# A change to a kernel

A Trainium2 kernel in raw Bass. Each change is traced through the code before it is run; then its result is given, and at the end why.

## The inputs

From the reference program:

~~~python
D_MODEL = 1024
BATCH = 1
SEQ = 512
DEPTH = 1
MEM_LEN = 256
HEAD_DIM = 64
CHUNK = 128
A_GROUPS = 4
A_WIDTH = D_MODEL // 2
A_GROUP_W = A_WIDTH // A_GROUPS
SWA_HEADS = 4
SWA_KV_HEADS = 2
SWA_WIDTH = SWA_HEADS * HEAD_DIM
SWA_KV_WIDTH = SWA_KV_HEADS * HEAD_DIM
WINDOW = 128
MEM_HEADS = 4
MEM_WIDTH = MEM_HEADS * HEAD_DIM
MIX_WIDTH = A_WIDTH + SWA_WIDTH + MEM_WIDTH
IN_WIDTH = 2 * A_WIDTH + SWA_WIDTH + 2 * SWA_KV_WIDTH + MEM_WIDTH + MIX_WIDTH
N_BUCKETS = 32
MAX_DISTANCE = 128
EPS = 1e-6
NEG = -1e30
CHUNK_2 = 64
Q_BLOCK = 128
N_HEADS = 16
N_KV_HEADS = 4
ROPE_DIM = HEAD_DIM // 4
ROPE_THETA = 500000.0
IDX_HEADS = 8
IDX_DIM = 64
TOPK_MAX = 256
SSD_D_INNER = 2 * D_MODEL
SSD_HEAD_DIM = 64
SSD_HEADS = SSD_D_INNER // SSD_HEAD_DIM
SSD_GROUPS = 4
SSD_STATE = 128
SSD_CONV = 4
SSD_XBC = SSD_D_INNER + 2 * SSD_GROUPS * SSD_STATE
N_EXPERT_GROUPS = 4
EXPERTS_PER_GROUP = 8
EXPERT_TOPK = 2
EXPERT_HIDDEN = 256
Q_W = N_HEADS * HEAD_DIM
IN_PROJ_W = sum(SPLITS)
def setup_inputs(seed=0):
    out = dict(first_inputs(seed))
    for name, value in second_inputs(seed + 1).items():
        if name != "x":
            out[name + "_2"] = value
    return out
def setup_inputs(seed=0):
    import zlib
    import numpy as np
    out = dict(_drawn_inputs(seed))
    spreads = {}
    factors = {'mem_norm_g': 4.134,
     'v_norm_b': 4.674,
     'attn_sinks': 4.891,
     'attn_norm_2': 2.69,
     'q_norm_2': 8.0,
     'k_norm_2': 7.108,
     'idx_k_norm_2': 5.445,
     'conv_b_2': 2.752,
     'ssd_norm_2': 3.827,
     'ffn_norm_2': 2.819,
     'b_route_group_2': 4.547,
     'b_route_expert_2': 5.974,
     'd_skip_2': 2.997}
    for name, (base, spread) in spreads.items():
        noise = np.random.default_rng([zlib.crc32(name.encode()), seed]).standard_normal(out[name].shape)
        drawn = base * np.exp(spread * noise) if base else spread * noise
        out[name] = __import__('jax').numpy.asarray(drawn.astype(out[name].dtype))
    for name, factor in factors.items():
        out[name] = (out[name] * factor).astype(out[name].dtype)
    return out
~~~

## The kernel

This version passes the check below. Parts that the changes do not touch are left out, as marked.

~~~python
from contextlib import ExitStack
import numpy as np
import concourse.bass as bass
from concourse import mybir
F32 = mybir.dt.float32
F32R = mybir.dt.float32r
ALU = mybir.AluOpType
ACT = mybir.ActivationFunctionType
AX = mybir.AxisListType
P = 128
S = 512
D = 1024
TT = S // P
KC = D // P
HALF = KC // 2
# ... lines 16 to 18 left out
HD = 64
# ... lines 20 to 41 left out
class Turns:
# ... lines 43 to 51 left out
    def whole(self, turn):
        if turn > 2:
            self.eng.wait_ge(self.free[(turn - 1) % 2], BANKS * ((turn - 1) // 2))
    def bank(self, m, turn):
        if turn > 2:
            self.eng.wait_ge(self.free[(turn - 1) % 2], BANKS * ((turn - 1) // 2 - 1) + m + 1)
# ... lines 58 to 122 left out
def program(nc, d, out):
# ... lines 124 to 132 left out
    with ExitStack() as ctx:
# ... lines 134 to 159 left out
        ps = [ctx.enter_context(nc.psum_tensor(f"ps{i}", [P, 4, 512], F32)) for i in range(2)]
# ... lines 161 to 173 left out
        def at(name, kib, shape, dt=F32):
# ... lines 175 to 180 left out
        stage = at("stage", 150, [P, 2, HALF, 512])
        w_hi, w_lo = at("w_hi", 166, [P, 2, HALF, 512], F32R), at("w_lo", 182, [P, 2, HALF, 512], F32R)
# ... lines 183 to 240 left out
        sz = [at(f"sz{g}", k, [P, TT, 512]) for g, k in enumerate((64, 48, 56, 88.25))]
        both = at("both", 64, [P, 4, 512])
        junk3 = at("junk3", 96.25, [P, 512])
        hT = [at(f"hT{i}", k, [P, HALF, S]) for i, k in enumerate((166, 182))]
# ... lines 245 to 260 left out
        w_gu = [at(f"w_gu{i}", k, [P, 2, KC, HID]) for i, k in enumerate((22, 46, 70, 94, 118, 142))]
        w_dn = [at(f"w_dn{i}", k, [P, 2, D]) for i, k in enumerate((38, 62, 86, 110, 134, 158))]
        xg = [at(f"xg{i}", k, [P, D]) for i, k in enumerate((190, 194, 182))]
        yg = [at(f"yg{i}", k, [P, D]) for i, k in enumerate((166, 170, 174))]
# ... lines 265 to 276 left out
        w_in_sem = [sem("w_even_in"), sem("w_odd_in")]
        w_split, hi_made = sem("w_split"), sem("hi_made")
# ... lines 279 to 371 left out
        for half in range(2):
# ... lines 373 to 376 left out
        def _(sp):
            tiles = [0]
            def tile(parts):
# ... lines 380 to 382 left out
                for dst, src in parts(stage[:, n % 2]):
                    sp.dma_start(dst, src).then_inc(w_in_sem[n % 2], 16)
# ... lines 385 to 406 left out
            for h in range(2):
                rows = slice(512 * h, 512 * (h + 1))
# ... lines 409 to 459 left out
                sp.dma_start(w_dn[b][:], e_down[e].rearrange("(p f) n -> p f n", p=P)).then_inc(dn_in[b // 2], 16)
            sp.wait_ge(lo_ready, LO_CHUNKS)
            for e in range(4):
                gate_up(e, e)
                down(e, e)
            sp.wait_ge(tile_ready, 2 * TT)
            gate_up(4, 4)
            down(4, 4)
            for t in range(TT):
                sp.wait_ge(tile_rows, t + 1)
                sp.dma_start(rows_dram[P * t:P * (t + 1), :], xn2[:, t, :]).then_inc(rows_saved, 16)
            for i in range(2):
                sp.wait_ge(xg_in[i], 16)
            gate_up(5, 5)
            down(5, 5)
            for s in range(AHEAD, STEPS):
                if spills(s):
                    continue
                i = pair_of(s)
                if i == 5:
                    sp.wait_ge(rt_step, 3)
                    sp.dma_start(share_dram.rearrange("(p a) o -> p (a o)", a=2 * TT), share[:].rearrange("p k t -> p (k t)")).then_inc(share_saved, 16)
                sp.wait_ge(gu_done, s - 2)
                for h in range(2):
                    gate_up(2 * i + h, buffers(s)[h])
                sp.wait_ge(dn_done, s - 2)
                for h in range(2):
                    down(2 * i + h, buffers(s)[h])
            sp.wait_ge(slots_set, 32)
            for s in range(LAST[0] - 3, LAST[0]):
                sp.wait_ge(y_out[s % 3], 16 * (s // 3 + 1))
            sp.wait_ge(dn_done, LAST[0])
            for t in range(TT):
                for k in range(2):
                    sp.dma_start(back[:, TT * k + t, :], y_dram[S * k + P * t:S * k + P * (t + 1), :]).then_inc(back_in[t], 16)
            for n, (c, t) in enumerate(OUT_ORDER):
                sp.wait_ge(out_ready, n + 1)
                half = slice(512 * c, 512 * (c + 1))
                sp.dma_start(out[0, P * t:P * (t + 1), half], xres[:, t, half]).then_inc(out_done, 16)
            sp.wait_ge(out_done, 16 * 2 * TT)
        @block.tensor
        def _(pe):
            turns = Turns(pe, turn_full, turn_free)
            tile = [0, 0]
            def parts(t, *ix):
                return t[0][ix], t[1][ix]
            x_parts, w_parts, ya_parts = (hi, lo), (w_hi, w_lo), (yah, yal)
            everything = slice(None)
            def weights():
                b = tile[0] % 2
                pe.wait_ge(w_split, tile[1] + tile[0] + 1)
                tile[0] += 1
                return b
            def half_ends(last, half):
                last.then_inc(w_used if half == 0 else turn_full, 1)
            def bank_ends(turn, last):
                pieces.setdefault(turn, chunks_done[0])
                chunks_done[0] += 1
                last.then_inc(bank_full, 1)
            def job(banks=None):
                s = turns.take(banks)
                job_ends.append(turns.k)
                return s, turns.k
            def features(*args, **kinds):
                for _ in feature_chunks(*args, **kinds):
                    pass
            def feature_chunks(x=x_parts, chunks=4, n=S, more=None, ready=None, banks=None):
                s, turn = job(banks)
                for half in range(2):
                    b = weights()
                    for m in range(chunks):
                        if half == 0 and m in (banks or ()):
                            turns.bank(m, turn)
                        for k in range(HALF):
                            if ready is not None and m == 0:
                                pe.wait_ge(lo_ready, ready + HALF * half + k + 1)
                            w = parts(w_parts, everything, b, k)
                            w = tuple(a[:, P * m:P * (m + 1)] for a in w)
                            last = matmul3(pe, ps[s][:, m, 0:n], w, parts(x, everything, HALF * half + k, slice(0, n)),
                                           half == 0 and k == 0, half == 1 and k == HALF - 1)
                        if m < chunks - 1:
                            if half == 1 and not more:
                                bank_ends(turn, last)
                            yield
                    if more:
                        last = more(s, b, half)
                    half_ends(last, half)
                    yield
            def tokens(*args, **kinds):
                for _ in token_chunks(*args, **kinds):
                    pass
            def token_chunks(x=x_parts, n=512, tiles=range(TT), ready=None, banks=None):
                s, turn = job(banks)
                for half in range(2):
                    b = weights()
                    for t in tiles:
                        if half == 0 and t in (banks or ()):
                            turns.bank(t, turn)
                        for k in range(HALF):
                            if ready is not None and t == 0 and HALF * half + k >= ready[0]:
                                pe.wait_ge(lo_ready, ready[1] + HALF * half + k + 1)
                            last = matmul3(pe, ps[s][:, t, 0:n],
                                           parts(x, everything, HALF * half + k, slice(P * t, P * (t + 1))),
                                           parts(w_parts, everything, b, k, slice(0, n)),
                                           half == 0 and k == 0, half == 1 and k == HALF - 1)
                        if t < TT - 1:
                            if half == 1:
                                bank_ends(turn, last)
                            yield
                    half_ends(last, half)
                    yield
            def tokens_by_tile():
                s, _ = job()
                for half in range(2):
                    b = weights()
                    for t in range(TT):
                        for k in range(HALF):
                            last = matmul3(pe, ps[s][:, t, :], parts(x_parts, everything, HALF * half + k, slice(P * t, P * (t + 1))),
                                           parts(w_parts, everything, b, k, slice(0, 512)),
                                           half == 0 and k == 0, half == 1 and k == HALF - 1)
                        if half == 1 and t < TT - 1:
                            last.then_inc(wo_tile, 1)
                    half_ends(last, half)
            def idle(place, times):
                for _ in range(times):
# ... lines 585 to 608 left out
            def turn_tiles(unit, base):
                sets = [turns.take(), None]
                def turn(t, i):
# ... lines 612 to 616 left out
                turn(0, 0)
                sets[1] = turns.take()
                turn(0, 1)
                for t in range(1, TT):
                    pe.wait_ge(unit_ready, base + t + 1)
                    for i in range(2):
                        last = turn(t, i)
# ... lines 624 to 636 left out
            def mem_values(s, b, half):
                for t in range(2):
                    for k in range(HALF):
                        last = matmul3(pe, ps[s][:, 2 + t, 0:MEM],
                                       parts(x_parts, everything, HALF * half + k, slice(P * t, P * (t + 1))),
                                       parts(w_parts, everything, b, k, slice(256, 512)),
                                       half == 0 and k == 0, half == 1 and k == HALF - 1)
                return last
            features(chunks=2, n=MEM, more=mem_values, ready=0, banks=())
# ... lines 646 to 648 left out
            features(ready=KC, banks=())
# ... lines 650 to 656 left out
            features()
            features(chunks=2)
# ... lines 659 to 674 left out
            features()
            def attention(batches, scores, values, nkb, pr, pT, base, inputs, beside=None, deep=1, den=None):
# ... lines 677 to 692 left out
                for i in range(1, batches + 2):
# ... lines 694 to 708 left out
                    if 0 <= b < batches:
# ... lines 710 to 729 left out
                        for h in range(0 if den else 4):
                            lanes = slice(HD * (h % 2), HD * (h % 2 + 1))
                            last = pe.matmul(p_r[lanes, P * (h // 2):P * (h // 2 + 1)], sm[:, 5, b % 4, h:h + 1].broadcast_to([P, HD]),
# ... lines 733 to 740 left out
            def scores1(b, s):
                n = b % 4
                for h in range(4):
                    lanes = slice(HD * (h % 2), HD * (h % 2 + 1))
                    if b < 4:
                        q, k = qT1[lanes, h // 2, P * n:P * (n + 1)], kT1[h // 2][lanes, P * max(n - 1, 0):P * (n + 1)]
                    else:
                        q, k = mqT[lanes, h // 2, P * n:P * (n + 1)], mkT[lanes, h // 2, :]
# ... lines 749 to 770 left out
            for half in range(2):
                b = weights()
                for k in range(HALF):
                    pe.wait_ge(lo_ready, 2 * KC + HALF + HALF * half + k + 1)
                    last = matmul3(pe, ps[s][0:SMALL, 0, :], parts((ws_hi, ws_lo), everything, b, k),
                                   parts(x_parts, everything, HALF * half + k, everything), half == 0 and k == 0, half == 1 and k == HALF - 1)
# ... lines 777 to 793 left out
            pe.wait_ge(iq_rows, 2)
            for t in range(TT):
                last = pe.transpose(ps[s][:, t, 0:P], ikt[:, t, :], ident[:])
            last.then_inc(turn_full, 1)
            for _ in chunks:
                pass
            pe.wait_ge(iqT_ready, 2)
            for n in range(1, TT):
                for h4 in range(1 if n == 1 else 2):
                    s = turns.take(ALL if h4 else None)
                    for h in range(8 if n == 1 else 4):
                        i = 4 * h4 + h
                        lanes = slice(HD * (i % 2), HD * (i % 2 + 1))
                        place = ps[s][:, 2 * (h % 2) + h // 4, 256 * (h // 2 % 2):256 * (h // 2 % 2 + 1)] if n == 1 else ps[s][:, h, 0:P * (n + 1)]
                        if h4:
                            turns.bank(h, turns.k)
                        last = pe.matmul(place, iqT[lanes, i // 2, P * n:P * (n + 1)],
                                         ikT[lanes, 0:P * (n + 1)], start=True, stop=True)
                    last.then_inc(turn_full, 1)
                if n < TT - 1:
                    tokens(banks=ALL)
            features(banks=ALL)
            pe.wait_ge(k_rows, 1)
            s = turns.take()
            for c in range(2):
                for t in range(TT):
                    last = pe.transpose(ps[s][:, c, P * t:P * (t + 1)], kvt[:, t, P * c:P * (c + 1)], ident[:])
            last.then_inc(turn_full, 1)
            features(banks=ALL)
            features()
            pe.wait_ge(q_rows, 1)
            turn_rows(lambda t, c: qt[:, t, P * c:P * (c + 1)])
            def scores2(b, s):
                n, g = query_block(b), b % 4
                for h in range(4):
                    lanes = slice(HD * (h % 2), HD * (h % 2 + 1))
                    last = pe.matmul(s[h][:, 0:P * (n + 1)], qT2[lanes, 2 * g + h // 2, P * n:P * (n + 1)],
                                     kT2[g // 2][lanes, g % 2, 0:P * (n + 1)], start=True, stop=True)
                return last
            def values2(b, c, out):
                n, g = query_block(b), b % 4
                for kb in range(n + 1):
                    for odd in range(2):
                        last = pe.matmul(out[HD * odd:HD * (odd + 1), P * c:P * (c + 1)],
                                         kvt[:, kb, 256 + HD * g:256 + HD * (g + 1)], pT2[:, 2 * c + odd, P * kb:P * (kb + 1)],
                                         start=(kb == 0), stop=(kb == n))
                return last
            attention(16, scores2, values2, lambda b: query_block(b) + 1, lambda b: pr2[:, b % 2], lambda b: pT2, 8, inputs2, feature_chunks, den=den2)
            pe.wait_ge(yah_ready, 16)
            pe.wait_ge(yal_ready, 16)
            features(ya_parts)
            features(ya_parts)
            def turn_back(n):
                pe.wait_ge(xs_ready, n)
                s = turns.take()
                src = bT if n == 1 else xsT[(n - 3) % 2]
                for t in range(TT):
                    for c in range(4):
                        last = pe.transpose(ps[s][:, t, P * c:P * (c + 1)], src[:, c, P * t:P * (t + 1)], ident[:])
                last.then_inc(turn_full, 1)
            features()
            turn_back(1)
            features()
            for j in range(3):
                features()
                turn_back(3 + j)
            pe.wait_ge(dt_step, 3)
            s = turns.take()
            for c in range(TT):
                pe.matmul(ps[s][:, 0, 64 * c:64 * c + 32], tri[:], dts[:, 1, c, :], start=True, stop=True)
                pe.matmul(ps[s][:, 0, 64 * c + 32:64 * c + 64], ones[:], dts[:, 1, c, :], start=True, stop=True)
            for c in range(TT):
                for q in range(4):
                    last = pe.matmul(ps[s][32 * q:32 * (q + 1), 1, P * c:P * (c + 1)], dts[:, 1, c, :], tri[:], start=True, stop=True)
            last.then_inc(turn_full, 1)
            tokens()
            turn_back(6)
            def products(c):
                tok = slice(P * c, P * (c + 1))
                s = turns.take(ALL)
                turns.bank(0, turns.k)
                for g in range(4):
                    last = pe.matmul(ps[s][:, 0, P * g:P * (g + 1)], bT[:, g, tok], cT[:, g, tok], start=True, stop=True)
                last.then_inc(turn_full, 1)
            def spread(c, half):
                s = turns.take(ALL)
                for b in range(4):
                    turns.bank(b, turns.k)
                    rows = slice(64 * (b % 2), 64 * (b % 2 + 1))
                    pe.matmul(ps[s][:, b, :].rearrange("p (h l) -> p h l", h=4), block_r[rows, :], bc(later_r[rows, :], 1, 4), start=True, stop=False)
                for j in range(4):
                    for b in range(4):
                        rows = slice(32 * b, 32 * (b + 1))
                        pick = 32 * b + 16 * half + 4 * b + j
                        last = pe.matmul(ps[s][:, b, P * j:P * (j + 1)], ident[rows, pick:pick + 1].broadcast_to([32, P]),
                                         acs_rows[rows, P * c:P * (c + 1)], start=False, stop=(j == 3))
                last.then_inc(turn_full, 1)
            products(0)
            pe.wait_ge(acs_copied, 1)
            pe.wait_ge(acs_ready, 1)
            for c in range(TT):
                tok = slice(P * c, P * (c + 1))
                for half in range(2):
                    spread(c, half)
                if c > 0:
                    pe.wait_ge(st_ready, c)
                    s = turns.take(ALL)
                    for g in range(4):
                        turns.bank(g, turns.k)
                        last = pe.matmul(ps[s][:, g, :], cT[:, g, tok], state[:, 512 * g:512 * (g + 1)], start=True, stop=True)
                    last.then_inc(turn_full, 1)
                tokens(n=256, banks=ALL)
                s = turns.take()
                for h in range(32):
                    if h % 8 == 0:
                        pe.wait_ge(m_ready, 4 * c + h // 8 + 1)
                    for l in (slice(0, HD), slice(HD, P)):
                        last = pe.matmul(ps[s][l, h // 8, HD * (h % 8):HD * (h % 8 + 1)], decay[:, h, l], xtok[:, c, HD * h:HD * (h + 1)],
                                         start=True, stop=True)
                last.then_inc(turn_full, 1)
                if c < TT - 1:
                    products(c + 1)
                    if c == TT - 2:
                        pe.drain().then_inc(bT_done, 1)
                    pe.wait_ge(xe_ready, c + 1)
# ... lines 919 to 927 left out
            for r in range(2):
# ... lines 929 to 931 left out
                features(ready=(3 + r) * KC + HALF, banks=())
                features()
# ... lines 934 to 939 left out
            s, _ = job()
            for half in range(2):
                b = weights()
                for t in range(TT):
# ... lines 944 to 946 left out
                    for k in range(HALF):
                        last = matmul3(pe, ps[s][:, t, :], parts(x_parts, everything, HALF * half + k, slice(P * t, P * (t + 1))),
                                       parts(w_parts, everything, b, k, slice(0, 512)),
# ... lines 950 to 952 left out
                half_ends(last, half)
# ... lines 954 to 958 left out
            for t in range(TT):
# ... lines 960 to 962 left out
                for k in range(KC):
                    for half in range(2):
                        tok = slice(P * t + HD * half, P * t + HD * (half + 1))
# ... lines 966 to 985 left out
            halves = (slice(0, CAP), slice(CAP, P))
# ... lines 987 to 1033 left out
                last.then_inc(dn_done, 1)
            def place(j, c, t):
                for y in (yh[j], yl[j]):
                    last = pe.matmul(p_out(c, t), place_r[j][:, t, :], y[:, c, :], start=(j == 0 and y is yh[0]), stop=(j == 1 and y is yl[1]))
                if j == 1:
                    last.then_inc(out_full, 1)
            pe.wait_ge(table_ready, 1)
            for a in range(4):
                at_a = slice(QUARTER * a, QUARTER * (a + 1))
                for g in range(4):
                    last = pe.matmul(p_part[at_a, g, :], ident[:, QUARTER * g:QUARTER * (g + 1)], tabf[:, 0, 0:PAIRS], start=True, stop=True)
            last.then_inc(part_made, 1)
            idle(ps[1][:, 2, 0:P], 20)
            turn_slot(0)
            idle(ps[1][:, 2, 0:P], 8)
            for s in range(STEPS):
                pe.wait_ge(xT_ready, s + 1)
                if s > 0:
                    pe.wait_ge(act_ready, s)
                project(s)
                if s == 0:
                    turn_slot(1)
                    pe.wait_ge(rt_step, 4)
                    for i in range(2 * TT):
                        last = pe.matmul(p_over, hot_r[:, i, :], over_c[:, i, :], start=(i == 0), stop=(i == 2 * TT - 1))
                    last.then_inc(over_made, 1)
                if s > 0:
                    down(s - 1)
                    if spills(s + 2):
                        turn_slot(s + 2)
                pe.wait_ge(act_ready, s + 1)
                if s == HALF_STEP:
                    last = pe.transpose(p_act[:, 0:P], act[:, 0:P], ident[:])
                else:
                    for f in range(2):
                        last = pe.transpose(p_act[:, P * f:P * (f + 1)], act[:, f:HID:2], ident[:])
                last.then_inc(act_turned, 1)
            down(STEPS - 1)
            pe.wait_ge(placing, 3)
            for c, t in OUT_ORDER[0:6]:
                place(0, c, t)
            pe.wait_ge(placing, 4)
            for c, t in OUT_ORDER[0:4]:
                place(1, c, t)
            pe.wait_ge(placing, 5)
            for c, t in OUT_ORDER[4:6]:
                place(1, c, t)
            for c, t in OUT_ORDER[6:8]:
                for j in range(2):
                    place(j, c, t)
        @block.gpsimd
        def _(pool):
            def split(b, n, hi=w_hi, lo=w_lo):
                for k in range(HALF):
                    nc.gpsimd.tensor_copy(hi[:, b, k, 0:n], stage[:, b, k, 0:n])
                pool.drain()
                for k in range(HALF):
                    last = nc.gpsimd.tensor_tensor(lo[:, b, k, 0:n], stage[:, b, k, 0:n], hi[:, b, k, 0:n].bitcast(F32), ALU.subtract)
                last.then_inc(w_split, 1)
            def low_halves():
                for b in range(2):
                    for k in range(HALF):
                        pool.wait_ge(hi_made, HALF * (b + 1) + k + 1)
                        last = nc.gpsimd.tensor_tensor(w_lo[:, b, k], stage[:, b, k], w_hi[:, b, k].bitcast(F32), ALU.subtract)
                    last.then_inc(w_split, 1)
            def split_job(i, n=512, before=0):
                for b in range(2):
                    pool.wait_ge(w_in_sem[b], 32 * i + 32)
                    if b == 0:
                        pool.wait_ge(w_used, i - before)
                    else:
                        pool.wait_ge(turn_full, job_ends[i - before - 1])
                    split(b, n)
            pool.wait_ge(w_in_sem[0], 32)
            for k in range(HALF):
                nc.gpsimd.tensor_copy(w_hi[:, 0, k], stage[:, 0, k]).then_inc(hi_made, 1)
            pool.wait_ge(w_in_sem[1], 32)
            for k in range(HALF):
                nc.gpsimd.tensor_copy(w_hi[:, 1, k], stage[:, 1, k])
            pool.drain()
            pool.wait_ge(w_split, 1)
            for k in range(HALF):
                last = nc.gpsimd.tensor_tensor(w_lo[:, 1, k], stage[:, 1, k], w_hi[:, 1, k].bitcast(F32), ALU.subtract)
            last.then_inc(w_split, 1)
            for i in range(1, JOB_SMALL):
                split_job(i, 256 if i == JOB_MQ else 512)
                if i == JOB_MQ + 3:
                    pool.wait_ge(ya_ready, 1)
                    for c in range(HALF):
                        nc.gpsimd.tensor_copy(hi[:, c], yT[:, c])
                    pool.drain()
                    for c in range(HALF):
                        last = nc.gpsimd.tensor_tensor(lo[:, c], yT[:, c], hi[:, c].bitcast(F32), ALU.subtract)
                    last.then_inc(ya_split, 1)
            pool.wait_ge(v_normed, 1)
            for b in range(2):
                pool.wait_ge(w_in_sem[b], 32 * JOB_SMALL + 32)
                split(b, SMALL, ws_hi, ws_lo)
            for i in range(JOB_SMALL + 1, JOBS):
                if i == JOB_SMALL + 1:
                    pool.wait_ge(tile_ready, TT)
                if i == JOB_LAST_Z:
                    low_halves()
                else:
                    split_job(i, 256 if JOB_Z <= i < JOB_Z + 4 else 512, before=1)
            pool.wait_ge(turn_full, job_ends[JOBS - 2])
            for b in (0, 1):
                nc.gpsimd.memset(xg[b][:], 0.0)
            pool.wait_ge(hot_made, 1)
            by_pair = hot[:].rearrange("p k t (q o) -> p (k t) q o", o=2)
            pair = rt[:, 4:6].rearrange("p a t n -> p (a t n)")[:, 0:2 * TT * PAIRS].rearrange("p (i q) -> p i q", q=PAIRS)
            nc.gpsimd.tensor_tensor(pair, by_pair[:, :, :, 0], by_pair[:, :, :, 1], ALU.add)
            pool.drain()
            nc.gpsimd.tensor_tensor(hot_c[:], pair, bc(token[:], 2, PAIRS), ALU.mult).then_inc(pairs_made, 1)
            pool.wait_ge(rt_step, 1)
            nc.gpsimd.memset(xg[2][:], 0.0)
            def gather(s):
                q = pair_of(s)
                if not whole(s):
                    quarters = rows_dram.rearrange("s (a n) -> (s a) n", a=4)
                    for g in range(4):
                        nc.gpsimd.indirect_dma_start(xg[s % 3][:, HID * g:HID * (g + 1)], None, quarters,
                                                     bass.IndirectOffsetOnAxis(ap=part_u[:, g, q:q + 1], axis=0),
                                                     bounds_check=4 * S - 1, oob_is_err=False).then_inc(xg_in[s % 3], 16)
                    return
                nc.gpsimd.indirect_dma_start(xg[s % 3][:], None, rows_dram, bass.IndirectOffsetOnAxis(ap=row_u[:, q:q + 1], axis=0),
                                             bounds_check=S - 1, oob_is_err=False).then_inc(xg_in[s % 3], 16)
            def slots(o):
                return (0,) if o == OVER_PAIRS - 1 else (0, 1)
            def overflow_gate_up(s):
                o = pair_of(s) - PAIRS
                for h in slots(o):
                    where = bass.IndirectOffsetOnAxis(ap=over_u[:, 2 * o + h:2 * o + h + 1], axis=0)
                    for c, w in ((0, e_gate), (1, e_up)):
                        nc.gpsimd.indirect_dma_start(w_gu[buffers(s)[h]][:, c].rearrange("p k n -> p (k n)"), None,
                                                     w.rearrange("e (p k) n -> (e p) (k n)", p=P), where,
                                                     bounds_check=N_EXP * P - 1, oob_is_err=False).then_inc(spill_gu_in[s % 3], 16)
            def overflow_down(s):
                o = pair_of(s) - PAIRS
                for h in slots(o):
                    where = bass.IndirectOffsetOnAxis(ap=over_u[:, 2 * o + h:2 * o + h + 1], axis=0)
                    nc.gpsimd.indirect_dma_start(w_dn[buffers(s)[h]][:].rearrange("p f n -> p (f n)"), None,
# ... lines 1176 to 1208 left out
                    pool.wait_ge(zero_set, 1)
                    for q in (pair_of(t) for t in LAST):
                        nc.gpsimd.indirect_dma_start(y_dram, bass.IndirectOffsetOnAxis(ap=out_u[:, q:q + 1], axis=0), zero[:], None,
                                                     bounds_check=2 * S - 1, oob_is_err=False).then_inc(slots_set, 16)
                if s == 10:
                    pool.wait_ge(share_saved, 16)
                    for j in range(2):
                        nc.gpsimd.indirect_dma_start(slot_share[:, j:j + 1], None, share_dram,
                                                     bass.IndirectOffsetOnAxis(ap=share_u[:, j:j + 1], axis=0),
                                                     bounds_check=2 * S - 1, oob_is_err=False).then_inc(slots_set, 16)
        @block.scalar
        def _(act_eng):
            A = act_eng
            turns = Turns(A, turn_full, turn_free)
            A.dma_start(*params[0]).then_inc(ident_in, 16)
            for dst, src in params[2::2]:
                A.dma_start(dst, src).then_inc(par_in, 16)
            def norm(rows, n, junk, k):
                for t in range(n):
                    A.activation(junk, rows(t), ACT.Square, accum_out=st[:, 0, k + t:k + t + 1])
                    A.drain()
                A.drain()
                A.activation(st[:, 1, k:k + n], st[:, 0, k:k + n], ACT.Sqrt, scale=1.0 / D, bias=st[:, 9, 0:1]).then_inc(rms_ready, 1)
            def high_parts(name, first=0, n=S, chunks=KC):
                for c0 in range(0, chunks, 4):
                    s = turns.see()
                    for c in range(4):
                        A.activation(hi[:, c0 + c, 0:n], ps[s][:, c, 0:n], ACT.Copy, scale=gain(name, first + c0 + c))\
                            .then_inc(hi_ready, 1)
            def by_bank(one, done=None):
                turn, s = turns.k + 1, turns.next_set()
                if turn not in pieces:
                    turns.see()
                for m in range(BANKS):
                    if turn in pieces and m < BANKS - 1:
                        A.wait_ge(bank_full, pieces[turn] + m + 1)
                    elif turn in pieces:
                        turns.see()
                    last = one(m, ps[s][:, m, :])
                    if m < BANKS - 1:
                        last.then_inc(turn_free[s], 1)
                if done:
                    last.then_inc(done, 1)
                    A.drain().then_inc(turn_free[s], 1)
                else:
                    last.then_inc(turn_free[s], 1)
            def softmax(b, base, width, src, dst, factors=None):
                k = b % 4
                A.wait_ge(max_ready, base + b + 1)
                for h in range(4):
                    last = A.activation(dst[:, h, 0:width], src[h][:, 0:width], ACT.Exp, bias=sm[:, 2, k, h:h + 1],
                                        scale=factors[:, h:h + 1] if factors is not None else 1.0, accum_out=sm[:, 1, k, h:h + 1])
                last.then_inc(exp_ready, 1)
            def norm_tile(t, junk, k, base):
                A.wait_ge(tile_ready, base + t + 1)
                A.activation(junk, xres[:, t, :], ACT.Square, accum_out=st[:, 0, k + t:k + t + 1])
                A.drain()
                A.activation(st[:, 1, k + t:k + t + 1], st[:, 0, k + t:k + t + 1], ACT.Sqrt, scale=1.0 / D, bias=st[:, 9, 0:1]).then_inc(root_ready, 1)
            A.wait_ge(setup_done, 1)
            A.activation(st[:, 9, 1:2], st[:, 9, 0:1], ACT.Sqrt)
            A.wait_ge(mem_in, 16)
            norm(lambda t: memb[:, t, :], 2, yT[:, 6:8, :].rearrange("p c n -> p (c n)"), 0)
            A.wait_ge(setup_done, 2)
            turns.skip()
            high_parts("mem", n=MEM)
            A.wait_ge(x_in, 16)
            norm(lambda t: xres[:, t, :], TT, yT[:, 6:8, :].rearrange("p c n -> p (c n)"), 4)
            A.wait_ge(recip_ready, 1)
            for t in range(2):
                last = A.activation(xn[:, t, :], xres[:, t, :], ACT.Copy, scale=st[:, 2, 4 + t:5 + t])
            last.then_inc(x_act, 1)
            s = turns.see()
            A.activation(mkT[:], ps[s][:, 0:2, 0:MEM], ACT.Copy)
            A.activation(mv[:], ps[s][:, 2:4, 0:MEM], ACT.Copy).then_inc(mkv_ready, 1)
            A.drain().then_inc(turn_free[s], BANKS)
            high_parts("pre")
            for dst, src in more_params[:REL_PARAMS]:
                A.dma_start(dst, src).then_inc(rel_in, 16)
            for dst, src in more_params[REL_PARAMS:]:
                A.dma_start(dst, src).then_inc(more_in, 16)
            def queries_of_first(m, p):
                if m < 2:
                    return A.activation(qT1[:, m, :], p, ACT.Copy, scale=HD ** -0.5)
                if m == 3:
                    return A.activation(svT[:], p, ACT.Copy)
                for g in range(2):
                    for odd in range(2):
                        last = A.activation(kT1[g][HD * odd:HD * (odd + 1)], p[HD * g:HD * (g + 1)], ACT.Copy)
                return last
            by_bank(queries_of_first, svT_ready)
            turns.skip()
            s = turns.see()
            A.activation(vt[:], ps[s][:], ACT.Gelu_apprx_tanh).then_inc(v_ready, 1)
            A.drain().then_inc(turn_free[s], BANKS)
            A.wait_ge(v_ready, 2)
            A.activation(st[:, 4, 0:16], st[:, 3, 0:16], ACT.Sqrt, scale=1.0 / P, bias=st[:, 9, 0:1]).then_inc(rms_ready, 1)
            s = turns.see()
            A.activation(uT[:], ps[s][:], ACT.Gelu_apprx_tanh).then_inc(u_ready, 1)
            A.drain().then_inc(turn_free[s], BANKS)
            s = turns.see()
            A.activation(mqT[:], ps[s][:, 0:2, :], ACT.Copy, scale=HD ** -0.5).then_inc(qkv1_ready, 2)
            A.drain().then_inc(turn_free[s], BANKS)
            turns.skip(2)
            s = turns.see()
            A.activation(zT[:, 0:4, :], ps[s][:], ACT.Silu).then_inc(z1_ready, 1)
            A.drain().then_inc(turn_free[s], BANKS)
            def turned_probabilities(b, base, width, dst):
                p_t = p_views[HOME[base]][1]
                A.wait_ge(t_full, 2 * (base + b) + 2)
                A.activation(dst[:, 2:4, 0:width], p_t[:, :, 0:width], ACT.Copy).then_inc(pT_ready[1], 1)
            def shares(b, base, dst):
                p_r = p_views[HOME[base]][3]
                A.wait_ge(r_full, base + b + 1)
                n = dst.shape[1]
                if b >= n:
                    A.wait_ge(y_made, base + b - n + 1)
                A.activation(dst[:, b % n, :], p_r[:, 0:256], ACT.Copy).then_inc(share_ready, 1)
            for i in range(8 + 1):
                if i < 4:
                    softmax(i, 0, P + 1 if i == 0 else 257, [pr1[:, i % 2, h] for h in range(4)], pr1[:, i % 2])
                elif i < 8:
                    softmax(i, 0, 256, scores_of(i, 0), pr1[:, i % 2])
                    A.drain().then_inc(s_free, 1)
                if i == 1:
                    by_bank(lambda m, p: A.activation(zT[:, 4 + m, :], p, ACT.Copy))
# ... lines 1334 to 1339 left out
            for j in (4, 6):
                A.wait_ge(y1_gated, j // 2 - 1)
                A.activation(hi[:, j:j + 2, :], yT[:, j:j + 2, :], ACT.Copy).then_inc(hi_ready, 2)
            for c in range(1):
# ... lines 1344 to 1347 left out
                A.activation(xn[:, :, 0:512], ps[s][:], ACT.Copy).then_inc(wo_ready, 1)
# ... lines 1349 to 1365 left out
            A.activation(small[:], ps[s][0:SMALL, 0, :], ACT.Copy).then_inc(small_turned, 1)
            A.drain().then_inc(turn_free[s], BANKS)
            s = turns.see()
            A.activation(iqt[:, 1:TT], ps[s][:, 1:TT], ACT.Copy).then_inc(index_rows, 1)
            A.drain().then_inc(turn_free[s], BANKS)
            s = turns.see()
            A.activation(smt[:], ps[s][:, 3, 0:TT * SMALL].rearrange("p (t n) -> p t n", t=TT), ACT.Copy).then_inc(index_rows, 1)
# ... lines 1373 to 1376 left out
            A.activation(iqT[:, :, P:S], ps[s][:, :, P:S], ACT.Copy, scale=HD ** -0.5).then_inc(iqT_ready, 1)
            A.activation(ikT[:].rearrange("p (t n) -> p t n", t=TT), ps[s][:, :, 0:P], ACT.Copy).then_inc(iqT_ready, 1)
            A.drain().then_inc(turn_free[s], BANKS)
            by_bank(lambda m, p: A.activation(kvt[:, m, :], p, ACT.Copy), index_rows)
            A.wait_ge(sq_ready, 2)
            A.activation(st[:, 4, 20:36], st[:, 3, 20:36], ACT.Sqrt, scale=1.0 / HD, bias=st[:, 9, 0:1]).then_inc(rms_ready, 1)
            for i in range(5):
# ... lines 1384 to 1397 left out
                if i in (0, 2):
                    by_bank(lambda m, p: A.activation(qt[:, m, 256 * i:256 * i + 512], p, ACT.Copy), q_ready)
# ... lines 1400 to 1405 left out
            for g in range(4):
                for odd in range(2):
                    last = A.activation(kT2[g // 2][HD * odd:HD * (odd + 1), g % 2, :], ps[s][HD * (g % 2):HD * (g % 2 + 1), g // 2, :], ACT.Copy)
# ... lines 1409 to 1418 left out
            for c in range(2):
                by_bank(lambda m, p: A.activation(qT2[:, 4 * c + m, :], p, ACT.Copy, scale=q_col[:, 0:1]), qT_ready)
            for i in range(16 + 2):
# ... lines 1422 to 1431 left out
                if b >= 0:
                    A.wait_ge(y_made, 8 + b + 1)
                    n, g = query_block(b), b % 4
                    A.activation(yah[:, 2 * g:2 * g + 2, P * n:P * (n + 1)],
                                 y2[:, b % 2, :].rearrange("p (c t) -> p c t", c=2), ACT.Copy).then_inc(yah_ready, 1)
            def into_conv(n):
# ... lines 1438 to 1440 left out
                A.activation(cpad[:, :, 3:3 + S], ps[s][:], ACT.Copy).then_inc(conv_in, 1)
# ... lines 1442 to 1445 left out
            def rows_back(dst):
                s = turns.see()
                A.activation(dst, ps[s][:], ACT.Copy).then_inc(xtok_ready, 1)
# ... lines 1449 to 1465 left out
            def high_half(b):
                A.wait_ge(w_in_sem[b], 32 * JOB_LAST_Z + 32)
                for k in range(HALF):
                    A.activation(w_hi[:, b, k], stage[:, b, k], ACT.Copy).then_inc(hi_made, 1)
# ... lines 1470 to 1476 left out
            for j in range(4):
                if j < 3:
                    into_conv(4 + j)
                else:
                    s = turns.see()
                    A.wait_ge(mT_saved, 16)
                    A.activation(acs_rows[:], ps[s][:, 1, :], ACT.Copy)
# ... lines 1484 to 1528 left out
            def scaled(r):
                A.wait_ge(recip_ready, 2 + r)
                for g in (2 * r, 2 * r + 1):
                    for t in range(2):
                        y = xtok[:, t, 512 * g:512 * (g + 1)]
                        last = A.activation(y, y, ACT.Copy, scale=st[:, 2, 32 + 4 * g + t:33 + 4 * g + t])
# ... lines 1535 to 1550 left out
            for c0 in (0, 4):
# ... lines 1552 to 1554 left out
                A.activation(hi[:, c0:c0 + 4, :], mT[:, c0:c0 + 4, :], ACT.Copy, scale=0.5).then_inc(hi_ready, 4)
# ... lines 1556 to 1564 left out
            for i in range(2):
                last = A.activation(hT[i][:, :, 2 * P:3 * P], ps[s][:, i, :].rearrange("p (c n) -> p c n", c=HALF), ACT.Copy)
            last.then_inc(h_act, 1)
            s = turns.see()
            A.activation(hT[0][:, :, 3 * P:4 * P], ps[s][:, 2, :].rearrange("p (c n) -> p c n", c=HALF), ACT.Copy).then_inc(h_act, 1)
            A.activation(st[:, 1, 16:20], st[:, 0, 16:20], ACT.Sqrt, scale=1.0 / D, bias=st[:, 9, 0:1]).then_inc(root_ready, 1)
            A.wait_ge(unit_ready, TT + 1)
            for t in range(TT):
                A.activation(xn2[:, t, :], xres[:, t, :], ACT.Copy, scale=st[:, 2, 16 + t:17 + t]).then_inc(tile_rows, 1)
# ... lines 1574 to 1577 left out
            def evacuate(s):
# ... lines 1579 to 1584 left out
                A.activation(yg[s % 3][0:p].rearrange("p (c n) -> p c n", c=2), ps[1][0:p, 0:2, :], ACT.Copy).then_inc(y_ready, 1)
            def high(s):
# ... lines 1587 to 1589 left out
                for c in range(2):
                    A.wait_ge(dn_done, LAST[0] + 2 * j + c + 1)
                    A.activation(yh[j][:, c], ps[1][:, c, :], ACT.Copy, scale=slot_share[:, j:j + 1]).then_inc(y_ready, 1)
            for s in range(STEPS):
# ... lines 1594 to 1603 left out
                A.activation(actT[:].rearrange("p f n -> p (f n)")[:, 0:n], ps[0][:, 1, 0:n], ACT.Copy).then_inc(actT_ready, 1)
            high(STEPS - 1)
        @block.vector
        def _(V):
# ... lines 1608 to 1622 left out
            def rope(x, heads, tiles=range(TT), tables=None):
                some = slice(tiles[0], tiles[-1] + 1)
# ... lines 1625 to 1648 left out
            V.wait_ge(w_in_sem[0], 32)
            for k in range(HALF):
                V.wait_ge(hi_made, k + 1)
                last = V.tensor_tensor(w_lo[:, 0, k], stage[:, 0, k], w_hi[:, 0, k].bitcast(F32), ALU.subtract)
# ... lines 1653 to 1878 left out
            for i in range(16 + 3):
# ... lines 1880 to 1896 left out
                if b >= 0:
                    nn, g = query_block(b), b % 4
                    V.wait_ge(yah_ready, b + 1)
                    o = (slice(None), slice(2 * g, 2 * g + 2), slice(P * nn, P * (nn + 1)))
# ... lines 1901 to 1984 left out
            for c in range(TT):
# ... lines 1986 to 2012 left out
                if c < TT - 1:
                    products(c + 1)
                    s = turns.see()
                    for g in range(BANKS):
                        lanes = slice(512 * g, 512 * (g + 1))
                        if c > 0:
                            last = V.tensor_tensor(state[:, lanes], state[:, lanes], ps[s][:, g, :], ALU.add)
                        else:
                            last = V.tensor_copy(state[:, lanes], ps[s][:, g, :])
# ... lines 2022 to 2282 left out
            def add_placed(c, t):
                V.wait_ge(out_full, 1 + OUT_ORDER.index((c, t)))
                half = slice(512 * c, 512 * (c + 1))
# ... lines 2286 to 2311 left out
~~~

## The check

Each version is built for the chip and then run in the instruction-level simulator with its race detector on. The run must end, and the outputs must be finite and agree with the reference within bounds. A version can fail by a data race, a semaphore race, a deadlock, NaN or inf, wrong values, a read of memory that it has not written, or a refusal by the build. The simulator fills memory that was never written with NaN and refuses most reads of bytes that still belong to an earlier tile. The race detector takes semaphore waits and drains, with what follows from them, as order. Queue order serves between TensorE's matmuls and transposes, except in the row-tile case below; on another engine it does not order a compute instruction's write after an earlier compute instruction's read, whatever the distance. It also counts as data races, when nothing orders them, two engines on one PSUM bank and 32-partition quadrant, reads included; two matmuls from different row tiles of one tiling mode into one bank and quadrant; and two Pool instructions in which different Q7 cores both read or both write the same 16 partitions, the cores being counted from each operand's start partition. A wait on an engine's compute instruction covers its earlier compute instructions. Most reads of SBUF or PSUM bytes last written under another tensor's name are refused, padding included.

## Change 1, to the kernel above

~~~diff
--- before.py
+++ after.py
@@ -520,6 +520,22 @@
                 s = turns.take(banks)
                 job_ends.append(turns.k)
                 return s, turns.k
+            def features_by_halves():
+                s, turn = job()
+                for half in range(2):
+                    b = weights()
+                    for m0 in (0, 2):
+                        for k in range(HALF):
+                            w, x = parts(w_parts, everything, b, k), parts(x_parts, everything, HALF * half + k, slice(0, S))
+                            for p, (i, j) in enumerate(((0, 0), (0, 1), (1, 0))):
+                                for order_of_rows in range(2):
+                                    for m in (m0, m0 + 1):
+                                        r = (m - m0 + order_of_rows) % 2
+                                        lanes = slice(HD * r, HD * (r + 1))
+                                        last = pe.matmul(ps[s][:, m, :], w[i][lanes, P * m:P * (m + 1)], x[j][lanes],
+                                                         start=half == 0 and k == 0 and p == 0 and order_of_rows == 0,
+                                                         stop=half == 1 and k == HALF - 1 and p == 2 and order_of_rows == 1)
+                    half_ends(last, half)
             def features(*args, **kinds):
                 for _ in feature_chunks(*args, **kinds):
                     pass
@@ -853,7 +869,7 @@
                 last.then_inc(turn_full, 1)
             features()
             turn_back(1)
-            features()
+            features_by_halves()
             for j in range(3):
                 features()
                 turn_back(3 + j)
~~~

### Trace

1. The diff, hunk by hunk.
- Hunk 1 adds `features_by_halves()` to the TensorE block. It calls `job()`, `weights()` and `half_ends`, reads `w_hi`/`w_lo` and `hi`/`lo` in 64-partition slices `lanes`, and writes all four banks of `ps[s]`. It increments `w_used` and `turn_full`, and never calls `bank_ends`, so `bank_full`, `pieces` and `chunks_done` are not touched.
- Hunk 2 replaces the `features()` after `turn_back(1)` by the new function.

2. Semaphore counts against the replaced call. `features()` ran with `chunks=4, n=S, more=None, ready=None, banks=None`. It made one `job(None)`, two `weights()` and two `half_ends`. The new function makes the same five calls, so `w_split` waits, `w_used`, `turn_full` and `job_ends` keep their numbering. `job()` passes `banks=None` to `turns.take` as before, so the wait for the set to be free is unchanged.

3. The lost `bank_ends`. The old call made three `bank_full` increments (half 1, m = 0, 1, 2) and set `pieces[turn]`. Does a reader now wait on increments that never come? The printed reader is `by_bank`: `if turn not in pieces: turns.see()`, and it waits on `bank_full` only `if turn in pieces`. The value it waits for is `pieces[turn] + m + 1`, where `pieces[turn]` is taken from `chunks_done[0]`, which rises together with the increments. Later turns therefore get values three lower, matching three fewer increments. The reader of this particular turn is probably `into_conv`, whose waiting lines are left out, as is any VectorE use of `pieces`. On the printed lines no wait is orphaned.

4. Operand shapes. `w[i]` is `w_hi[:, b, k]` or `w_lo[:, b, k]`, shape [128, 512]. `w[i][lanes, P*m:P*(m+1)]` is [64, 128]. `x[j][lanes]` is [64, 512]. The output `ps[s][:, m, :]` is [128, 512] fp32, 2 KiB per partition, exactly one bank. Both operands start at partition `HD * r`, 0 or 64. The Trainium skill, "TensorE: Matmul & The Clock Gate", states that the row of the tile position follows the start partition of the two SBUF operands and must be one of 0, 32, 64, 96; both values qualify and agree for `lhsT` and `rhs`. The weights are `F32R`; the declaration of `hi`/`lo` is left out. The Trainium skill does not say that a 64-row float32r matmul is refused, so the printed lines give no ground for a refusal.

5. Who writes the bytes read. `w_hi[:, b, k, 0:512]` and `w_lo` are written by `split(b, n)` with n = 512 outside the `JOB_Z` jobs, and `weights()` waits on `w_split`. The replaced call read columns `P*m:P*(m+1)` for m = 0..3 and `x` over `slice(0, S)` on all 128 partitions. The two `lanes` slices cover the same bytes under the same names. Nothing new is read.

6. The loop by hand, half 0, m0 = 0, k = 0, p = 0, with `r = (m - m0 + order_of_rows) % 2`:
- #1: order 0, m 0, r 0, rows 0-63, bank 0, start
- #2: order 0, m 1, r 1, rows 64-127, bank 1, start
- #3: order 1, m 0, r 1, rows 64-127, bank 0
- #4: order 1, m 1, r 0, rows 0-63, bank 1

Then p = 1: #5 r 0 bank 0, #6 r 1 bank 1, #7 r 1 bank 0, #8 r 0 bank 1. A middle trip (half 0, m0 = 2, k = 2) repeats the pattern on banks 2 and 3. The last trip (half 1, m0 = 2, k = 3, p = 2) ends with r 1 into bank 2 and r 0 into bank 3, both with `stop`. The total is 2·2·4·3·2·2 = 192 matmuls.

7. Accumulation flags. `start` holds for half 0, k 0, p 0, order 0, which is once per bank: #1, #2 and their twins at m0 = 2. Each start clears the written-bits of its own bank only, and all four groups live in different banks. Each bank then collects both row halves for each of 8 K-chunks and 3 products (hi·hi, hi·lo, lo·hi). The body of `matmul3` is left out; by arithmetic the sum covers the full contraction with the usual three terms. Values would be right if the writes were ordered.

8. Row tiles on one bank. Do two matmuls of different row tiles write one bank and quadrant without order? #1 writes bank 0, partitions 0-127, from row tile 0. #3 writes bank 0, partitions 0-127, from row tile 64. Both have K = 64, M = 128, so the tiling mode is the same. Between them stands only #2. No `then_inc`, `wait_ge` or `drain` is inside the loops; the only waits are in `job()` and `weights()`. The check takes queue order between TensorE's matmuls and transposes, except between matmuls from different row tiles of one tiling mode into one bank and quadrant. The Trainium skill, "PSUM — Partial Sum Buffer", states that different row tiles cannot access one bank at the same time and that software must synchronise them.

9. Could #2 carry the order? The chain #1 → #2 → #3 has #2 and #3 in the same row tile 64, so queue order serves from #2 to #3. The link #1 → #2 crosses row tiles, from 0 to 64, but into different banks, and no wait or drain in it shows that #1 is complete. So #1 may still be writing bank 0 when #3 starts, as far as the stated rule goes. The arrangement keeps neighbours apart: #1/#2 and #3/#4 use different banks, and #2/#3 and #4/#5 share a row tile. It separates the conflicting pairs #1/#3 and #2/#4 by one instruction only, which is not a wait or a drain. The race on `ps[s]` bank 0 is present on every schedule.

10. Comparison with the passing code, as the possible escape. In the indexer scores for `n == 1`, the place is bank `2 * (h % 2) + h // 4`, so each bank is written by one row tile only. In `scores1`/`scores2` head h writes `s[h]`. In `spread`, bank b gets rows `64 * (b % 2)` and later rows `32 * b`, which are 64-row and 32-row modes, different tiling modes. For n > 1, h goes to bank h. None of these printed places puts two row tiles of one mode into one bank within a turn, so none shows that one intervening matmul suffices.

11. Neighbours on TensorE. Before come the full-array transposes of `turn_back(1)` into the other set; after comes `features()` into the other set as well. The final `turn_full` increment sits on the last matmul, and a wait on an engine's compute instruction covers its earlier compute instructions, so the reader and the `split_job` overwrite of the weights stay ordered.

12. Weighing. Counts, reads and flags close. A build refusal of the 64-row float32r form would come first, but no printed line supports it. The conflict between #1 and #3 is structural and is met within the first three matmuls of the new function. The remaining doubt is whether the detector credits the same-row-tile neighbour #2 as order for #3. The forecast is a data race on PSUM bank 0 of `ps[s]` between row tiles 0 and 64.

Verdict before the run: it fails with a data race (chance of passing: 27 in 100).

### Result

The version failed with a data race.

~~~text
PsumBankConflict: PSUM bank conflict (core 0): PE WRITE(ps1) and the earlier PE WRITE(ps1) both use PSUM bank 4, partitions 0-31, and nothing orders them: the earlier instruction is PE instruction #2808 and engine PE is only synchronized with PE instructions through #2791. PSUM collision: two Tensor Engine matmuls from different row tiles (stationary operands at SBUF partitions 0 and 64, tiling mode 64x128) write the same PSUM bank quadrant (partitions 0-127 and 0-127) without ordering. The PE array runs different row tiles of one tiling mode concurrently; on trn2 this is NRT error 1004 (PSUM_COLLISION) at 4 or more fp32 columns per matmul and silently wrong sums at 1-2 columns.
Prior Instruction I-3838 :  PE Matmult wait:S[w_split]>=45 out=[dt.float32@ps1_set:[[2048, 128], [1, 512]]] in=[dt.float32r@hi_50_set:[[4096, 64], [1, 512]], dt.float32r@w_hi_53_set:[[4096, 64], [1, 128]]] start_tensor_calc=True stop_tensor_calc=False tile_size=(64, 128) tile_position=(0, 0) 
Current Instruction I-3840 :  PE Matmult out=[dt.float32@ps1_set:[[2048, 128], [1, 512]]] in=[dt.float32r@hi_50_set+262144:[[4096, 64], [1, 512]], dt.float32r@w_hi_53_set+262144:[[4096, 64], [1, 128]]] start_tensor_calc=False stop_tensor_calc=False tile_size=(64, 128) tile_position=(64, 0) 
~~~

## Trying a fix

Steps 8 and 9 found this fault. I-3838 (earlier, PE #2808, `tile_position=(0, 0)`) is #1 and I-3840 (current, `(64, 0)`) is #3, both at `ps1` bank 0, the message's bank 4. PE is synchronized only through #2791. A drain must separate the row tiles.

~~~diff
--- before.py
+++ after.py
@@ -526,8 +526,10 @@
                     b = weights()
                     for m0 in (0, 2):
-                        for k in range(HALF):
-                            w, x = parts(w_parts, everything, b, k), parts(x_parts, everything, HALF * half + k, slice(0, S))
-                            for p, (i, j) in enumerate(((0, 0), (0, 1), (1, 0))):
-                                for order_of_rows in range(2):
+                        for order_of_rows in range(2):
+                            if order_of_rows == 1:
+                                pe.drain()
+                            for k in range(HALF):
+                                w, x = parts(w_parts, everything, b, k), parts(x_parts, everything, HALF * half + k, slice(0, S))
+                                for p, (i, j) in enumerate(((0, 0), (0, 1), (1, 0))):
                                     for m in (m0, m0 + 1):
                                         r = (m - m0 + order_of_rows) % 2
~~~

Between drains each bank meets one row tile. The drain at `m0 = 2`, half 0, orders banks 0 and 1 into half 1; the drain at `m0 = 0`, half 1, orders banks 2 and 3. Each bank keeps one `start`, one `stop` and 48 products. The semaphore counts stay. The risks are a left-out reader that needs the lost `bank_full` steps, and changed rounding from the new summing order. Both look small. Chance of passing: 87 in 100.

The patched version passed the check.

The run confirms that one `pe.drain()` between the row orders gives the order and that values and counts close; the patched version was not run on a chip. It cures the fault and keeps the row-tiled pairs, with four drains added. The cause's "must" is too strong: a semaphore wait would also serve. Whether a left-out reader used the lost `bank_full` steps is not printed; the pass shows no harm. No printed line shows another place to mend.

## Why change 1 failed

The rule comes from the message and the check: queue order does not order TensorE writes from different row tiles of one tiling mode into one bank and quadrant. Before the change, `features()` gave `matmul3` operands on all 128 partitions, so there was no second row tile.

On a chip (not run), the Trainium skill, "PSUM — Partial Sum Buffer", states that software must synchronise such writes, and that a collision raises error 1004 from 4 fp32 columns up; these matmuls write 512.

The trace in hindsight. Steps 8 and 9 decided it, and their conclusion on #1 and #3 holds. Two side statements are false. Step 5, "n = 512 outside the `JOB_Z` jobs": `JOB_MQ` also uses 256, and the first job fills `w_hi` and `w_lo` without `split`. Step 8, "No `then_inc`, `wait_ge` or `drain` is inside the loops": `for half` holds the `then_inc` of `half_ends` and the wait of `weights()`; the inner loops hold none. The first result settles that the build accepts 64-row float32r matmuls and that #2 gives the detector no order. Step 3 (this turn's reader), step 7 (`matmul3`), step 10 (the banks of `s[h]`) and step 11 ("the other set") rested on left-out lines. The patched version's pass bears out the counts of step 3 and the sums and flags of step 7.

To carry over. When a change splits a matmul's contraction into row tiles, list row tile and PSUM bank for each matmul in issue order. Two row tiles of one tiling mode that write one bank and quadrant need a semaphore wait or drain between them; the check does not accept a matmul into another bank as order. Doing all of one row tile's work on a bank before the other's keeps the drains few.
